# A change to a kernel

A Trainium2 kernel in Tile. Each change is traced through the code before it is run; then its result is given, and at the end why.

## The inputs

From the reference program:

~~~python
D_MODEL = 1024
BATCH = 1
SEQ = 1024
DEPTH = 1
RET_HEADS = 4
RET_DK = 128
RET_DV = 256
RET_CHUNK = 128
SWA_HEADS = 8
SWA_KV_HEADS = 2
SWA_DH = 64
WINDOW = 128
D_FF = 4 * D_MODEL
EPS = 1e-6
RET_QK = RET_HEADS * RET_DK
RET_V = RET_HEADS * RET_DV
SWA_Q = SWA_HEADS * SWA_DH
SWA_KV = SWA_KV_HEADS * SWA_DH
IN_SPLITS = (RET_QK, RET_QK, RET_V, RET_V, SWA_Q, SWA_KV, SWA_KV, D_MODEL, D_MODEL)
D_IN = sum(IN_SPLITS)
SPLIT_IDX = tuple(int(i) for i in np.cumsum(IN_SPLITS)[:-1])
MIX_WIDTH = D_MODEL
POOL_WIDTH = MIX_WIDTH // 2
POOL_WINDOWS = (2, 4, 8, 16)
N_POOL_GROUPS = len(POOL_WINDOWS)
POOL_GROUP_WIDTH = POOL_WIDTH // N_POOL_GROUPS
ATTN_WIDTH = MIX_WIDTH - POOL_WIDTH
HEAD_DIM = 64
N_HEADS = ATTN_WIDTH // HEAD_DIM
IN_WIDTH = POOL_WIDTH + 3 * ATTN_WIDTH + N_HEADS
D_FF_2 = 4 * D_MODEL
BLOCK_Q = 128
LN_EPS = 1e-5
NEG_INF = -1e30
ALPHA = float((2.0 * DEPTH) ** 0.25)
BETA = float((8.0 * DEPTH) ** -0.25)
_drawn_inputs = setup_inputs
def setup_inputs(seed=0):
    out = dict(first_inputs(seed))
    for name, value in second_inputs(seed + 1).items():
        if name != "x":
            out[name + "_2"] = value
    return out
def setup_inputs(seed=0):
    import zlib
    import numpy as np
    out = dict(_drawn_inputs(seed))
    spreads = {}
    factors = {'post_mix_norm': 3.557,
     'pre_mlp_norm': 4.133,
     'post_mlp_norm': 4.521,
     'b_f_2': 4.328,
     'pool_scale_2': 3.191,
     'ln2_b_2': 2.667}
    for name, (base, spread) in spreads.items():
        noise = np.random.default_rng([zlib.crc32(name.encode()), seed]).standard_normal(out[name].shape)
        drawn = base * np.exp(spread * noise) if base else spread * noise
        out[name] = __import__('jax').numpy.asarray(drawn.astype(out[name].dtype))
    for name, factor in factors.items():
        out[name] = (out[name] * factor).astype(out[name].dtype)
    return out
~~~

## The kernel

This version passes the check below. Parts that the changes do not touch are left out, as marked.

~~~python
from contextlib import ExitStack
import numpy as np
import concourse.bass as bass
import concourse.tile as tile
from concourse import mybir
from concourse._compat import with_exitstack
F32 = mybir.dt.float32
R32 = mybir.dt.float32r
BF16 = mybir.dt.bfloat16
AF = mybir.ActivationFunctionType
ALU = mybir.AluOpType
T = 1024
D = 1024
EPS = 1e-6
LN_EPS = 1e-5
ALPHA = float(2.0 ** 0.25)
# ... lines 17 to 20 left out
BIG = 3.0e38
class Act:
    def __init__(self, pool, nk, tag, name):
        self.pool, self.nk, self.tag, self.name = pool, nk, tag, name
        self.t = {}
    def tile(self, part, th, kp):
        key = (part, th, kp)
        if key not in self.t:
            self.t[key] = self.pool.tile(
                [128, 2, 512], R32, tag=self.tag, name=f"{self.name}{part}{th}{kp}")
        return self.t[key]
    def rhs(self, part, k, th):
        return self.tile(part, th, k // 2)[:, k % 2, :]
    def lhs(self, part, k, t):
        return self.tile(part, t // 4, k // 2)[:, k % 2, (t % 4) * 128:(t % 4 + 1) * 128]
@with_exitstack
def body(ctx, tc, I, out, cfg):
    nc = tc.nc
    pool = lambda name, **kw: ctx.enter_context(tc.tile_pool(name=name, **kw))
    cp = pool("const", bufs=1)
    sp = pool("sb", bufs=1)
    pp = pool("ps", bufs=1, space=bass.MemoryType.PSUM)
    dp = pool("dr", bufs=1, space=bass.MemoryType.DRAM)
    B = cfg
    def big(tag, dt=F32, name="big", shape=(128, 1024)):
        return sp.tile(list(shape), dt, tag=tag, name=name, bufs=B[tag])
    def half(tag="e", dt=F32, name="half", shape=(128, 512)):
        return sp.tile(list(shape), dt, tag=tag, name=name, bufs=B[tag])
    def small(w=8, name="small"):
        return sp.tile([128, w], F32, tag="s", name=name, bufs=B["s"])
    def psum(tag, shape=(128, 512)):
        return pp.tile(list(shape), F32, tag=tag, name="ps_" + tag, bufs=B["ps" + tag])
    act = nc.scalar.activation
    tt = nc.vector.tensor_tensor
    stt = nc.vector.scalar_tensor_tensor
    ptt = nc.gpsimd.tensor_tensor
    dma = nc.sync.dma_start
    def copy(out, in_, scale=1.0):
        act(out, in_, AF.Copy, scale=scale)
    def load(src, n=1024, name="raw", tag="raw"):
        t = sp.tile([128, 1040 if tag == "raw" else 1024], F32, tag=tag, name=name, bufs=B[tag])
        dma(out=t[:, :n], in_=src)
        return t
    def split(dst_h, dst_l, src):
        copy(dst_h, src)
        tt(dst_l, src, dst_h.bitcast(F32), ALU.subtract)
    def weights(src, n=1024, tag="w"):
        raw = load(src, n)
        wd = 1040 if tag == "w" else 1024
        h = sp.tile([128, wd], R32, tag=tag, name="wh", bufs=B[tag])
        l = sp.tile([128, wd], R32, tag=tag, name="wl", bufs=B[tag])
# ... lines 72 to 101 stand in the diff
    upper = cp.tile([128, 128], F32, name="upper")
    vec = cp.tile([128, 128], F32, name="vec")
    junk = cp.tile([128, 512], BF16, name="junk")
    dma(out=vec, in_=I["vec"])
    NV = {}
    o = 0
    for nm, w in VEC:
        NV[nm] = vec[:, o:o + w]
        o += w
    mhalf = NV["mhalf"]
    hT = Act(sp, 8, "a", "hT")
    hT.pool = type("P", (), {"tile": lambda self, s, d, tag, name: sp.tile(s, d, tag=tag, name=name, bufs=B[tag])})()
# ... lines 114 to 122 stand in the diff
                g = NV["g_pre"][:, k:k + 1]
# ... lines 124 to 150 stand in the diff
    def ths(th):
        return slice(th * 512, (th + 1) * 512)
    def stack_q(dst):
        def ev(th, ps, scaled=True):
            q = half("e", name="q32")
            H = half("e", R32, name="qH")
            L = half("e", R32, name="qL")
            if scaled:
                tt(q, ps, Rbc[:, ths(th)], ALU.mult)
            else:
                copy(q, ps)
            split(H, L, q)
            for i in range(2):
                s = slice(i * 64, (i + 1) * 64)
                dma(out=dst[i][0:64, ths(th)].bitcast(F32), in_=H[s].bitcast(F32))
                dma(out=dst[i][64:128, ths(th)].bitcast(F32), in_=L[s].bitcast(F32))
        return ev
    def stack_k(dst_h, dst_l):
        def ev(th, ps, scaled=True):
            q = half("e", name="k32")
            H = half("e", R32, name="kH")
            L = half("e", R32, name="kL")
            if scaled:
                tt(q, ps, Rbc[:, ths(th)], ALU.mult)
            else:
                copy(q, ps)
            split(H, L, q)
            for i in range(2):
                s = slice(i * 64, (i + 1) * 64)
                for o in (0, 64):
# ... lines 181 to 239 stand in the diff
    ms_d = [dp.tile([128, T], F32, name=f"ms{m}") for m in range(8)]
    def gate(src, m, dst):
        def ev(th, ps):
# ... lines 243 to 256 stand in the diff
    nc.vector.tensor_scalar(nsink, NV["sinks"], -1.0, None, ALU.mult)
    wA = I["w_in_a"]
    kh = [big("a", R32, "kh") for _ in range(2)]
    kl = [big("a", R32, "kl") for _ in range(2)]
    VVs = [big("a", R32, "VV", (128, 8, 128)) for _ in range(2)]
    ev_k = stack_k(kh, kl)
# ... lines 263 to 266 left out
    def ev_v(th, ps):
        v = half("e", name="v32")
        tt(v, ps, Rbc[:, ths(th)], ALU.mult)
        pt = psum("x", (128, 4, 128))
        for j in range(4):
            nc.tensor.transpose(pt[:, j, :], v[:, j * 128:(j + 1) * 128], ident)
        for g in range(2):
            V = VVs[g][:, 4 * th:4 * th + 4, :]
            split(V[:, :, 0:64], V[:, :, 64:128], pt[:, :, g * 64:(g + 1) * 64])
    for th in range(2):
        unit_half(wk, hT, th, 8, 0, ev_k)
        unit_half(wv, hT, th, 8, 0, ev_v)
    def q_units(g):
        qs = [big("a", R32, "qs") for _ in range(4)]
# ... lines 281 to 297 stand in the diff
        z = load(zs_d[m], name="zs", tag="t")
        act(z[:, :1024], z[:, :1024], AF.Sigmoid)
        def ev(th, ps):
            y = half("e", name="ys")
            tt(y, ps, z[:, ths(th)], ALU.mult)
            dma(out=ms_d[m][:, ths(th)], in_=y)
        for th in range(2):
# ... lines 305 to 327 stand in the diff
            pt = psum("x", (128, 4, 128))
            ps = psum("x", (128, 4, 128))
            for j in range(4):
                c = slice((4 * gq + j) * 128, (4 * gq + j + 1) * 128)
                nc.tensor.transpose(pt[:, j, :], kT[:, c], ident)
            for j in range(4):
                c = slice((4 * gq + j) * 128, (4 * gq + j + 1) * 128)
                nc.tensor.matmul(ps[:, j, :], lhsT=kT[:, c], rhs=qT[:, c], start=True, stop=True)
            kd.append(half("pt", name="kd", shape=(128, 4, 128)))
            copy(kd[-1], pt, scale=NV["ret_kd"][:, h:h + 1])
# ... lines 338 to 354 stand in the diff
                else:
                    nc.vector.tensor_copy(s2, kv)
                s = s2
            st = small(8, "bn")
            mv = small(8, "mv")
            nc.vector.bn_stats(st[:, 0:6], o)
            nc.vector.bn_aggr(mv[:, 0:2], st[:, 0:6])
            tt(mv[:, 2:3], mv[:, 1:2], NV["ret_eps"][:, h:h + 1], ALU.add)
            rsqrt(mv[:, 3:4], mv[:, 2:3])
# ... lines 364 to 379 stand in the diff
        act(z[:, :1024], z[:, :1024], AF.Sigmoid)
        ys = load(ms_d[m], name="ysl", tag="t")
        def ev(th, ps):
            y = half("e", name="yr")
            tt(y, ps, z[:, ths(th)], ALU.mult)
            ptt(y, y, ys[:, ths(th)], ALU.add)
            split(mT.rhs(0, m, th), mT.rhs(1, m, th), y)
        unit_a(I["w_ret_out"][m], retT, ev)
    def out_rows(wsrc):
        return [weights(wsrc[k * 128:(k + 1) * 128, :], tag="t" if k < 3 else "a") for k in range(8)]
    def natural(a, ws, t, ks):
        res = []
        for hf in range(2):
            ps = psum("m")
            mm3(ps, [([a.lhs(0, k, t), a.lhs(1, k, t)], [p[:, ths(hf)] for p in w])
                     for k, w in zip(ks, ws)])
            res.append(ps)
        return res
# ... lines 398 to 403 left out
    def to_act(a, t, halves_of):
        th, o = t // 4, (t % 4) * 128
        for kp in range(4):
            pt = psum("x", (128, 2, 256))
            for kk in range(2):
                for j in range(2):
                    k = 2 * kp + kk
                    nc.tensor.transpose(pt[:, kk, j * 128:(j + 1) * 128],
                                        halves_of[j][k // 4][:, (k % 4) * 128:(k % 4 + 1) * 128], ident)
            split(a.tile(0, th, kp)[:, :, o:o + 256], a.tile(1, th, kp)[:, :, o:o + 256], pt)
    def gain(name):
        t = big("gain", name=name)
        dma(out=t, in_=I[name].partition_broadcast(128))
        return t
    x1_d = [dp.tile([128, D], F32, name=f"x1{t}") for t in range(8)]
    x2_d = [dp.tile([128, D], F32, name=f"x2{t}") for t in range(8)]
    ws = out_rows(I["w_out"])
    g1, g2 = gain("post_mix_norm"), gain("pre_mlp_norm")
    h2T = new_act(8, "h2T")
# ... lines 423 to 436 stand in the diff
        rs = mean_rsqrt(q, EPS)
# ... lines 438 to 447 stand in the diff
            def ev_of(k):
                def ev(th, ps):
                    rl = half("e", name="relu")
                    act(rl, ps, AF.Relu)
                    H, L = uT.rhs(0, k, th), uT.rhs(1, k, th)
                    act(H, rl, AF.Square)
# ... lines 454 to 456 left out
            if g == 0:
                wu = [weights(w_up[k]) for k in range(3)]
                for th in range(2):
                    for k in range(3):
                        unit_half(wu[k], a, th, 8, 0, ev_of(k))
                unit_a(w_up[3], a, ev_of(3))
            else:
                for k in range(4):
                    unit_a(w_up[4 * g + k], a, ev_of(k))
# ... lines 466 to 471 stand in the diff
                    for hf in range(2):
                        tt(acc[t][:, ths(hf)], ps[hf], acc[t][:, ths(hf)], ALU.add)
                if g == 7:
                    final(t, acc[t])
    def first1(t, ps):
        acc = big("a", name="acc")
        for hf in range(2):
            copy(acc[:, ths(hf)], ps[hf])
        return acc
    x2T = new_act(8, "x2T")
    pend = []
# ... lines 483 to 500 stand in the diff
        def ev(t, ps):
# ... lines 502 to 508 stand in the diff
        bp = half("h", name="lsb", shape=(128, 4, 64))
        y, mn, s, z = (ap[:, i, :] for i in range(4))
        q, pre = bp[:, 0, :], bp[:, 1, :]
        f = F.rearrange("p t h -> p (t h)")
        stt(y, f, -1.0, f, ALU.mult, ALU.max)
        act(y, y, AF.Exp, scale=-1.0)
# ... lines 515 to 527 left out
        ones = half("e", name="ones2", shape=(128, 128))
        nc.vector.memset(ones, 1.0)
        ps = psum("x")
        nc.tensor.matmul(ps[:, :64], lhsT=upper, rhs=mn, start=True, stop=False)
        nc.tensor.matmul(ps[:, :64], lhsT=ones, rhs=pre, start=False, stop=True)
        copy(y, ps[:, :64], scale=-8.0)
        ps2 = psum("x")
        nc.tensor.transpose(ps2[:64, :128], y, ident)
        row = half("h", name="crow_sb", shape=(128, 128))
# ... lines 537 to 552 stand in the diff
        split(pw[:, 0, :], pw[:, 1, :], raw[:, :128])
        u = big("t", name="u")
        unit_a(wA2[8 + g], x2T, lambda th, ps: copy(u[:, ths(th)], ps))
        win = 2 << g
        src = u
        for i in range(g + 1):
# ... lines 559 to 568 stand in the diff
            split(H, L, src[:, ths(th)])
            ps = psum("m")
            mm3(ps, [([pw[:, i, :] for i in range(2)], [H, L])])
# ... lines 572 to 657 stand in the diff
            nc.vector.bn_stats(st[:, 6 * hf:6 * hf + 6], zs[hf])
        mv = small(8, "lmv")
        nc.vector.bn_aggr(mv[:, 0:2], st[:, 0:12].rearrange("p (c s) -> p c s", s=6))
        nc.vector.tensor_scalar(mv[:, 2:3], mv[:, 1:2], LN_EPS, None, ALU.add)
        rsqrt(mv[:, 3:4], mv[:, 2:3])
        for hf in range(2):
            z = zs[hf]
# ... lines 665 to 690 stand in the diff
        for hf in range(2):
            stt(acc[:, ths(hf)], xr[:, ths(hf)], ALPHA, ps[hf], ALU.mult, ALU.add)
        return acc
    gb = []
    def final2(t, acc):
        if t == 0:
            gb.append(gain("ln2_g_2"))
            gb.append(gain("ln2_b_2"))
# ... lines 699 to 704 stand in the diff
def _pack_a(w):
    K, N = w.shape
    return np.ascontiguousarray(
        w.reshape(K // 128, 128, N // 128, 128).transpose(2, 1, 0, 3).reshape(N // 128, 128, K))
def _pack_b(w):
# ... lines 710 to 735 left out
def host_arrays(inp):
# ... lines 737 to 751 left out
    vg = []
# ... lines 753 to 792 left out
    I = {n: nc.dram_tensor(f"in_{n}_dram", a.shape, F32, kind="ExternalInput").ap() for n, a in arrays.items()}
# ... lines 794 to 803 left out
~~~

## The check

Each version is built for the chip and then run in the instruction-level simulator with its race detector on. The run must end, and the outputs must be finite and agree with the reference within bounds. A version can fail by a data race, a semaphore race, a deadlock, NaN or inf, wrong values, a read of memory that it has not written, or a refusal by the build. The simulator fills memory that was never written with NaN and refuses most reads of bytes that still belong to an earlier tile. Tile gives a tile its slot at its first write; tiles of one tag take their slots in the order in which the code first writes them, while other ready work may be reordered; a deadlock over slots is found when the kernel is built.

## Change 1, to the kernel above

~~~diff
--- before.py
+++ after.py
@@ -72,30 +72,64 @@
         split(h[:, :n], l[:, :n], raw[:, :n])
         return h, l
     PASSES = ((0, 0), (0, 1), (1, 0))
-    def mm3(ps, terms):
+    def mm3_steps(ps, terms):
         n = 3 * len(terms)
         i = 0
         for L, R in terms:
             for a, b in PASSES:
                 nc.tensor.matmul(ps, lhsT=L[a], rhs=R[b], start=i == 0, stop=i == n - 1)
                 i += 1
-    def unit_half(w, a, th, nk, off, evict):
+            yield 3
+    def run(steps):
+        for _ in steps:
+            pass
+    def mm3(ps, terms):
+        run(mm3_steps(ps, terms))
+    def half_steps(w, a, th, nk, off, evict):
         ps = psum("m")
-        mm3(ps, [([p[:, off + k * 128:off + (k + 1) * 128] for p in w],
-                  [a.rhs(0, k, th), a.rhs(1, k, th)]) for k in range(nk)])
+        yield from mm3_steps(ps, [([p[:, off + k * 128:off + (k + 1) * 128] for p in w],
+                                   [a.rhs(0, k, th), a.rhs(1, k, th)]) for k in range(nk)])
         evict(th, ps)
-    def unit_a(src, a, evict, nk=8):
+    def unit_half(*args):
+        run(half_steps(*args))
+    def a_steps(src, a, evict, nk=8):
         w = weights(src, nk * 128)
         for th in range(2):
-            unit_half(w, a, th, nk, 0, evict)
-    def unit_b(srcs, a, evict, n):
+            yield from half_steps(w, a, th, nk, 0, evict)
+    def unit_a(*args):
+        run(a_steps(*args))
+    def b_steps(srcs, a, evict, n):
         ws = [weights(s, 4 * n) for s in srcs]
         for t in range(8):
             ps = psum("m")
-            mm3(ps[:, :n], [([a.lhs(0, k, t), a.lhs(1, k, t)],
-                             [p[:, (k % 4) * n:(k % 4 + 1) * n] for p in ws[k // 4]])
-                            for k in range(8)])
+            yield from mm3_steps(ps[:, :n], [([a.lhs(0, k, t), a.lhs(1, k, t)],
+                                              [p[:, (k % 4) * n:(k % 4 + 1) * n] for p in ws[k // 4]])
+                                             for k in range(8)])
             evict(t, ps)
+    def unit_b(*args):
+        run(b_steps(*args))
+    class Filler:
+        def __init__(self):
+            self.q = []
+            self.credit = 0.0
+        def add(self, *steps):
+            self.q.extend(steps)
+        def __call__(self, n):
+            self.credit += n
+            while self.credit > 0 and self.q:
+                try:
+                    self.credit -= next(self.q[0])
+                except StopIteration:
+                    self.q.pop(0)
+            if not self.q:
+                self.credit = 0.0
+        def finish(self, steps):
+            while any(s is steps for s in self.q):
+                self(3)
+        def drain(self):
+            while self.q:
+                self(3)
+    fill = Filler()
     def rsqrt(dst, src):
         ptt(dst, src, mhalf[:, 0:1].to_broadcast(list(dst.shape)), ALU.pow)
     ident = cp.tile([128, 128], F32, name="ident")
@@ -114,9 +148,10 @@
     APOOL = hT.pool
     def new_act(nk, name):
         return Act(APOOL, nk, "a", name)
+    ssq = [big("a", name="ssq", shape=(128, 2, 512)) for _ in range(2)]
     def load_xT(th):
         for kp in range(4):
-            raw = load(I["xT"][th, kp], name="xTraw")
+            raw = load(I["xT"][th, kp], name="xTraw", tag="a")
             h, l = hT.tile(0, th, kp), hT.tile(1, th, kp)
             for j in range(2):
                 k = 2 * kp + j
@@ -124,27 +159,33 @@
                 s = raw[:, j * 512:(j + 1) * 512]
                 copy(h[:, j, :], s, scale=g)
                 stt(l[:, j, :], s, g, h[:, j, :].bitcast(F32), ALU.mult, ALU.subtract)
+            S = ssq[th].rearrange("p j t -> p (j t)")
+            if kp == 0:
+                act(S, raw, AF.Square)
+            else:
+                act(raw, raw, AF.Square)
+                ptt(S, S, raw, ALU.add)
     r = cp.tile([128, 8], F32, name="r")
-    ss = small(16, "ss")
     Rbc = big("gain", name="Rbc")
     def sumsq(dst, src_halves):
         for i, s in enumerate(src_halves):
             act(junk, s, AF.Square, accum_out=dst[:, i:i + 1])
     def load_r():
-        for t in range(8):
-            raw = load(I["x"][t * 128:(t + 1) * 128, :], name="xraw")
-            sumsq(ss[:, 2 * t:2 * t + 2], [raw[:, 0:512], raw[:, 512:1024]])
-        ms = small()
-        s2 = ss.rearrange("p (t h) -> p t h", h=2)
-        tt(ms, s2[:, :, 0], s2[:, :, 1], ALU.add)
-        nc.vector.tensor_scalar(ms, ms, 1.0 / D, EPS, ALU.mult, ALU.add)
-        rsqrt(r, ms)
         ones = half("e", name="ones", shape=(128, 128))
         nc.vector.memset(ones, 1.0)
         for th in range(2):
+            S = ssq[th]
+            tt(S[:, 0, :], S[:, 0, :], S[:, 1, :], ALU.add)
             ps = psum("x")
             for j in range(4):
-                dg = half("e", name="dg", shape=(128, 128))
+                nc.tensor.matmul(ps[:, j:j + 1], lhsT=S[:, 0, j * 128:(j + 1) * 128], rhs=ones[:, 0:1],
+                                 start=True, stop=True)
+            rt = r[:, 4 * th:4 * th + 4]
+            nc.vector.tensor_scalar(rt, ps[:, 0:4], 1.0 / D, EPS, ALU.mult, ALU.add)
+            rsqrt(rt, rt)
+            ps = psum("x")
+            for j in range(4):
+                dg = half("h", name="dg", shape=(128, 128))
                 nc.vector.tensor_scalar(dg, ident, r[:, 4 * th + j:4 * th + j + 1], None, ALU.mult)
                 nc.tensor.matmul(ps[:, j * 128:(j + 1) * 128], lhsT=ones, rhs=dg, start=True, stop=True)
             copy(Rbc[:, th * 512:(th + 1) * 512], ps)
@@ -181,59 +222,58 @@
                     dma(out=dst_h[i][o:o + 64, ths(th)].bitcast(F32), in_=H[s].bitcast(F32))
                     dma(out=dst_l[i][o:o + 64, ths(th)].bitcast(F32), in_=L[s].bitcast(F32))
         return ev
-    swa_d = [[dp.tile([128, T], F32, name=f"swa{p}{k}") for k in range(4)] for p in range(2)]
-    def store_heads(dst, o2, heads, cols):
+    swa_d = [[dp.tile([256, T], F32, name=f"swa{p}{g}") for g in range(2)] for p in range(2)]
+    def store_heads(dst, o2, cols):
         for p in range(2):
-            for j, hd in enumerate(heads):
-                dma(out=dst[p][hd // 2][(hd % 2) * 64:(hd % 2 + 1) * 64, cols],
-                    in_=o2[p * 64:(p + 1) * 64, j, :])
-    def swa_attention(g, qs, kh, kl, VV):
-        bias = big("gain", name="bias")
-        dma(out=bias, in_=I["swa_bias"][g])
+            dma(out=dst[p][:, cols].rearrange("(h d) i -> d h i", d=64), in_=o2[p * 64:(p + 1) * 64])
+    def swa_scores(g, n, bias, qs, kh, kl):
+        W = 256 if n else 128
+        j0 = (n - 1) * 128 if n else 0
         b3 = bias.rearrange("p (r j) -> p r j", r=4)
-        for n in range(8):
-            W = 256 if n else 128
-            j0 = (n - 1) * 128 if n else 0
-            p = big("t", name="p", shape=(128, 4, 256))
-            st = small(16, "st")
-            for rr in range(2):
-                ps = psum("x")
-                for j in range(2):
-                    q = qs[2 * rr + j][:, n * 128:(n + 1) * 128]
-                    o = ps[:, j * 256:j * 256 + W]
-                    nc.tensor.matmul(o, lhsT=q, rhs=kh[:, j0:j0 + W], start=True, stop=False)
-                    nc.tensor.matmul(o, lhsT=q, rhs=kl[:, j0:j0 + W], start=False, stop=True)
-                    h = 2 * rr + j
-                    nc.vector.tensor_tensor_reduce(
-                        out=p[:, h, :W], in0=o, in1=b3[:, h, 256 - W:], scale=-0.125,
-                        scalar=nsink[:, 4 * g + h:4 * g + h + 1], op0=ALU.add, op1=ALU.min,
-                        accum_out=st[:, h:h + 1])
+        p = big("t", name="p", shape=(128, 4, 256))
+        st = small(16, "st")
+        for rr in range(2):
+            ps = psum("x")
+            for j in range(2):
+                q = qs[2 * rr + j][:, n * 128:(n + 1) * 128]
+                o = ps[:, j * 256:j * 256 + W]
+                nc.tensor.matmul(o, lhsT=q, rhs=kh[:, j0:j0 + W], start=True, stop=False)
+                nc.tensor.matmul(o, lhsT=q, rhs=kl[:, j0:j0 + W], start=False, stop=True)
+                h = 2 * rr + j
+                nc.vector.tensor_tensor_reduce(
+                    out=p[:, h, :W], in0=o, in1=b3[:, h, 256 - W:], scale=-0.125,
+                    scalar=nsink[:, 4 * g + h:4 * g + h + 1], op0=ALU.add, op1=ALU.min,
+                    accum_out=st[:, h:h + 1])
+        for h in range(4):
+            act(p[:, h, :W], p[:, h, :W], AF.Exp, bias=st[:, h:h + 1], scale=-1.0,
+                accum_out=st[:, 4 + h:5 + h])
+        es = small(8, "es")
+        tt(es[:, 0:4], st[:, 0:4], nsink[:, 4 * g:4 * g + 4], ALU.subtract)
+        act(es[:, 0:4], es[:, 0:4], AF.Exp)
+        tt(es[:, 0:4], es[:, 0:4], st[:, 4:8], ALU.add)
+        nc.vector.reciprocal(es[:, 4:8], es[:, 0:4])
+        for h in range(4):
+            nc.vector.tensor_scalar(p[:, h, :W], p[:, h, :W], es[:, 4 + h:5 + h], None, ALU.mult)
+        return p, j0, W // 128
+    def swa_values(g, n, VV, p, j0, nb):
+        pts = []
+        for b in range(nb):
+            pt = psum("x")
             for h in range(4):
-                act(p[:, h, :W], p[:, h, :W], AF.Exp, bias=st[:, h:h + 1], scale=-1.0,
-                    accum_out=st[:, 4 + h:5 + h])
-            es = small(8, "es")
-            tt(es[:, 0:4], st[:, 0:4], nsink[:, 4 * g:4 * g + 4], ALU.subtract)
-            act(es[:, 0:4], es[:, 0:4], AF.Exp)
-            tt(es[:, 0:4], es[:, 0:4], st[:, 4:8], ALU.add)
-            nc.vector.reciprocal(es[:, 4:8], es[:, 0:4])
-            ptt(p[:, :, :W], p[:, :, :W],
-                es[:, 4:8].rearrange("p (h o) -> p h o", o=1).to_broadcast([128, 4, W]), ALU.mult)
-            nb = W // 128
-            o2 = psum("x")
-            i = 0
-            for b in range(nb):
-                pt = psum("x")
-                for h in range(4):
-                    nc.tensor.transpose(pt[:, h * 128:(h + 1) * 128], p[:, h, b * 128:(b + 1) * 128], ident)
-                H = half("pt", R32, name="PTh")
-                L = half("pt", R32, name="PTl")
-                split(H, L, pt)
-                v = VV[:, j0 // 128 + b, :]
-                nc.tensor.matmul(o2, lhsT=v, rhs=H, start=b == 0, stop=False)
-                nc.tensor.matmul(o2, lhsT=v, rhs=L, start=False, stop=b == nb - 1)
-            os = half("pt", name="os", shape=(128, 4, 128))
-            copy(os.rearrange("p r i -> p (r i)"), o2)
-            store_heads(swa_d, os, range(4 * g, 4 * g + 4), slice(n * 128, (n + 1) * 128))
+                nc.tensor.transpose(pt[:, h * 128:(h + 1) * 128], p[:, h, b * 128:(b + 1) * 128], ident)
+            H = half("pt", R32, name="PTh")
+            L = half("pt", R32, name="PTl")
+            split(H, L, pt)
+            pts.append((H, L))
+            fill(SC)
+        o2 = psum("x")
+        for b, (H, L) in enumerate(pts):
+            v = VV[:, j0 // 128 + b, :]
+            nc.tensor.matmul(o2, lhsT=v, rhs=H, start=b == 0, stop=False)
+            nc.tensor.matmul(o2, lhsT=v, rhs=L, start=False, stop=b == nb - 1)
+        os = half("pt", name="os", shape=(128, 4, 128))
+        copy(os.rearrange("p r i -> p (r i)"), o2)
+        store_heads([swa_d[p][g] for p in range(2)], os, slice(n * 128, (n + 1) * 128))
     nsink = cp.tile([128, 8], F32, name="nsink")
     zr_d = [dp.tile([128, T], F32, name=f"zr{m}") for m in range(8)]
     zs_d = [dp.tile([128, T], F32, name=f"zs{m}") for m in range(8)]
@@ -243,14 +283,40 @@
             z = half("e", name="z")
             tt(z, ps, Rbc[:, ths(th)], ALU.mult)
             dma(out=dst[m][:, ths(th)], in_=z)
-        unit_a(src, hT, ev)
-    def act_from_dram(a, k, tiles):
-        raws = [load(t, name="rel") for t in tiles]
-        s = raws[0][:, :1024]
-        if len(raws) == 2:
-            tt(s, s, raws[1][:, :1024], ALU.add)
+        return a_steps(src, hT, ev)
+    def act_from_dram(a, k, summands, tag="e"):
         for th in range(2):
-            split(a.rhs(0, k, th), a.rhs(1, k, th), s[:, ths(th)])
+            ts = []
+            for tiles in summands:
+                t = half(tag, name="rel")
+                o = 0
+                for x in tiles:
+                    n = x.shape[0]
+                    dma(out=t[o:o + n, :], in_=x[:, ths(th)])
+                    o += n
+                ts.append(t)
+            if len(ts) == 2:
+                tt(ts[0], ts[0], ts[1], ALU.add)
+            split(a.rhs(0, k, th), a.rhs(1, k, th), ts[0])
+    def head_qk(h):
+        qT = big("t", name="qT")
+        kT = big("t", name="kT")
+        for i, dst in enumerate((qT, kT)):
+            unit_a(wA[14 + 2 * h + i], hT,
+                   lambda th, ps: tt(dst[:, ths(th)], ps, Rbc[:, ths(th)], ALU.mult))
+        return qT, kT
+    def head_vg(h):
+        v = [big("t", name="v", shape=(128, 4, 256)) for _ in range(2)]
+        sg = [big("t", name="sg", shape=(128, 4, 256)) for _ in range(2)]
+        def ev_v(t, ps):
+            copy(v[t // 4][:, t % 4, :], ps[:, :256], scale=r[:, t:t + 1])
+        def ev_g(t, ps):
+            s = half("h", name="sig", shape=(128, 256))
+            act(s, ps[:, :256], AF.Sigmoid, scale=r[:, t:t + 1])
+            stt(sg[t // 4][:, t % 4, :], ps[:, :256], r[:, t:t + 1], s, ALU.mult, ALU.mult)
+        unit_b(I["w_in_b"][2 * h], hT, ev_v, 256)
+        unit_b(I["w_in_b"][2 * h + 1], hT, ev_g, 256)
+        return v, sg
     load_xT(0)
     dma(out=ident, in_=I["ident"])
     dma(out=upper, in_=I["upper"])
@@ -281,17 +347,49 @@
         for j in range(2):
             unit_a(wA[2 + 2 * g + j], hT, stack_q(qs[2 * j:2 * j + 2]))
         return qs
-    qs = q_units(0)
-    swa_attention(0, qs, kh[0], kl[0], VVs[0])
-    qs = q_units(1)
-    for m in range(4):
-        gate(wA[6 + m], m, zs_d)
-    swa_attention(1, qs, kh[1], kl[1], VVs[1])
-    for m in range(4, 8):
-        gate(wA[6 + m], m, zs_d)
+    def q_steps(g, qs):
+        for j in range(2):
+            yield from a_steps(wA[2 + 2 * g + j], hT, stack_q(qs[2 * j:2 * j + 2]))
+    def new_qs():
+        return [big("a", R32, "qs") for _ in range(4)]
+    qs = [new_qs(), None]
+    run(q_steps(0, qs[0]))
+    def swa_bias(g):
+        bias = big("gain", name="bias")
+        dma(out=bias, in_=I["swa_bias"][g])
+        return bias
+    items = [(g, n) for g in range(2) for n in range(8)]
+    bias = [swa_bias(0), None]
+    state = {}
+    def scores(i):
+        if i >= len(items):
+            return
+        g, n = items[i]
+        if bias[g] is None:
+            bias[g] = swa_bias(g)
+        state[i] = swa_scores(g, n, bias[g], qs[g], kh[g], kl[g])
+    scores(0)
+    qs[1] = new_qs()
+    q1 = q_steps(1, qs[1])
+    fill.add(q1, *[gate(wA[6 + m], m, zs_d) for m in range(8)])
+    fill(18)
+    scores(1)
     swaT = new_act(4, "swaT")
-    for k in range(4):
-        act_from_dram(swaT, k, [swa_d[0][k], swa_d[1][k]])
+    def load_swa(g):
+        for k in range(2):
+            act_from_dram(swaT, 2 * g + k, [[swa_d[p][g][k * 128:(k + 1) * 128, :]] for p in range(2)])
+    for i, (g, n) in enumerate(items):
+        fill(SA)
+        if i == 6:
+            fill.finish(q1)
+        scores(i + 2)
+        fill(SB)
+        swa_values(g, n, VVs[g], *state.pop(i))
+        if i == 10:
+            load_swa(0)
+    load_swa(1)
+    fill.drain()
+    qk0 = head_qk(0)
     for m in range(8):
         if m % 2 == 0:
             w = weights(I["w_swa_out"][m // 2])
@@ -305,23 +403,6 @@
             unit_half(w, swaT, th, 4, (m % 2) * 512, ev)
     retT = new_act(8, "retT")
     gamma = 1.0 - np.exp2(-5.0 - np.arange(RET_H))
-    def head_proj(h):
-        qT = big("t", name="qT")
-        kT = big("t", name="kT")
-        for i, dst in enumerate((qT, kT)):
-            unit_a(wA[14 + 2 * h + i], hT,
-                   lambda th, ps: tt(dst[:, ths(th)], ps, Rbc[:, ths(th)], ALU.mult))
-        v = [big("t", name="v", shape=(128, 4, 256)) for _ in range(2)]
-        sg = [big("t", name="sg", shape=(128, 4, 256)) for _ in range(2)]
-        def ev_v(t, ps):
-            copy(v[t // 4][:, t % 4, :], ps[:, :256], scale=r[:, t:t + 1])
-        def ev_g(t, ps):
-            s = half("h", name="sig", shape=(128, 256))
-            act(s, ps[:, :256], AF.Sigmoid, scale=r[:, t:t + 1])
-            stt(sg[t // 4][:, t % 4, :], ps[:, :256], r[:, t:t + 1], s, ALU.mult, ALU.mult)
-        unit_b(I["w_in_b"][2 * h], hT, ev_v, 256)
-        unit_b(I["w_in_b"][2 * h + 1], hT, ev_g, 256)
-        return qT, kT, v, sg
     def retention(h, qT, kT, v, sg):
         AT, kd = [], []
         for gq in range(2):
@@ -338,17 +419,27 @@
             AT.append(half("pt", name="AT", shape=(128, 4, 128)))
             stt(AT[-1], ps, NV["ret_w"][:, h:h + 1],
                 upper.rearrange("p (o i) -> p o i", o=1).to_broadcast([128, 4, 128]), ALU.mult, ALU.mult)
+        fill(RP)
         s = None
+        ys = {}
+        def finish(n):
+            pt = psum("x")[:, :256]
+            for j in range(2):
+                nc.tensor.transpose(pt[:, j * 128:(j + 1) * 128], ys[n][:, j * 128:(j + 1) * 128], ident)
+            H, L = (retT.tile(p, n // 4, h)[:, :, (n % 4) * 128:(n % 4 + 1) * 128] for p in range(2))
+            split(H, L, pt.rearrange("p (k i) -> p k i", k=2))
         for n in range(8):
             c = slice(n * 128, (n + 1) * 128)
             vn = v[n // 4][:, n % 4, :]
+            if n < 7:
+                kv = psum("x")[:, :256]
+                nc.tensor.matmul(kv, lhsT=kd[n // 4][:, n % 4, :], rhs=vn, start=True, stop=True)
             o = psum("x")[:, :256]
             nc.tensor.matmul(o, lhsT=AT[n // 4][:, n % 4, :], rhs=vn, start=True, stop=n == 0)
+            fill(RC)
             if n:
                 nc.tensor.matmul(o, lhsT=qT[:, c], rhs=s, start=False, stop=True)
             if n < 7:
-                kv = psum("x")[:, :256]
-                nc.tensor.matmul(kv, lhsT=kd[n // 4][:, n % 4, :], rhs=vn, start=True, stop=True)
                 s2 = half("h", name="state", shape=(128, 256))
                 if n:
                     stt(s2, s, float(gamma[h] ** 128), kv, ALU.mult, ALU.add)
@@ -364,16 +455,18 @@
             y = half("h", name="ret_y", shape=(128, 256))
             stt(y, o, mv[:, 0:1], sg[n // 4][:, n % 4, :], ALU.subtract, ALU.mult)
             copy(y, y, scale=mv[:, 3:4])
-            pt = psum("x")[:, :256]
-            for j in range(2):
-                nc.tensor.transpose(pt[:, j * 128:(j + 1) * 128], y[:, j * 128:(j + 1) * 128], ident)
-            H, L = (retT.tile(p, n // 4, h)[:, :, (n % 4) * 128:(n % 4 + 1) * 128] for p in range(2))
-            split(H, L, pt.rearrange("p (k i) -> p k i", k=2))
+            ys[n] = y
+            fill(RC)
+            if n:
+                finish(n - 1)
+        fill(RC)
+        finish(7)
     for h in range(RET_H):
-        hp = head_proj(h)
-        retention(h, *hp)
-        for m in (2 * h, 2 * h + 1):
-            gate(wA[22 + m], m, zr_d)
+        qk = head_qk(h) if h else qk0
+        vg = head_vg(h)
+        fill.add(*[gate(wA[22 + m], m, zr_d) for m in (2 * h, 2 * h + 1)])
+        retention(h, *qk, *vg)
+        fill.drain()
     mT = new_act(8, "mT")
     for m in range(8):
         z = load(zr_d[m], name="zr", tag="t")
@@ -423,14 +516,16 @@
     prev = []
     for t in range(8):
         ps = natural(mT, ws, t, range(8))
-        xr = load(I["x"][t * 128:(t + 1) * 128, :], name="xres")
+        if t in (3, 5, 7):
+            to_act(h2T, t - 3, prev[t - 3:t - 1])
+        xr = load(I["x"][t * 128:(t + 1) * 128, :], name="xres", tag="t")
         q = small()
         sumsq(q, ps)
         rs = mean_rsqrt(q, EPS)
         xs = [half("e" if t % 2 else "pt", name="x1") for _ in range(2)]
         for hf in range(2):
             stt(xs[hf], ps[hf], rs, g1[:, ths(hf)], ALU.mult, ALU.mult)
-            ptt(xs[hf], xs[hf], xr[:, ths(hf)], ALU.add)
+            (ptt if t < 6 else tt)(xs[hf], xs[hf], xr[:, ths(hf)], ALU.add)
             dma(out=x1_d[t][:, ths(hf)], in_=xs[hf])
         q = small()
         sumsq(q, xs)
@@ -438,10 +533,8 @@
         for hf in range(2):
             stt(xs[hf], xs[hf], rs, g2[:, ths(hf)], ALU.mult, ALU.mult)
         prev.append(xs)
-        if len(prev) == 2:
-            to_act(h2T, t - 1, prev)
-            prev = []
-    def mlp(a, w_up, w_dn, first, final):
+    to_act(h2T, 6, prev[6:8])
+    def mlp(a, w_up, w_dn, first, final, late=lambda t: None):
         acc = [None] * 8
         for g in range(8):
             uT = new_act(4, "uT")
@@ -466,6 +559,8 @@
             ws = [weights(w_dn[(4 * g + k) * 128:(4 * g + k + 1) * 128, :], tag="t" if k < 3 else "w") for k in range(4)]
             for t in range(8):
                 ps = natural(uT, ws, t, range(4))
+                if g == 7:
+                    late(t)
                 if g == 0:
                     acc[t] = first(t, ps)
                 else:
@@ -483,18 +578,21 @@
     def final1(t, acc):
         if t == 0:
             pend.append(gain("post_mlp_norm"))
-        xr = load(x1_d[t], name="x1r")
+        xr = load(x1_d[t], name="x1r", tag="t")
         hv = [acc[:, ths(0)], acc[:, ths(1)]]
         q = small()
         sumsq(q, hv)
         rs = mean_rsqrt(q, EPS)
         stt(acc, acc, rs, pend[0], ALU.mult, ALU.mult)
-        ptt(acc, acc, xr[:, :1024], ALU.add)
+        (ptt if t < 6 else tt)(acc, acc, xr[:, :1024], ALU.add)
         dma(out=x2_d[t], in_=acc)
         pend.append(hv)
-        if t % 2:
-            to_act(x2T, t - 1, pend[-2:])
-    mlp(h2T, I["w_up"], I["w_down"], first1, final1)
+        if t == 7:
+            to_act(x2T, 6, pend[7:9])
+    def late1(t):
+        if t in (3, 5, 7):
+            to_act(x2T, t - 3, pend[t - 2:t])
+    mlp(h2T, I["w_up"], I["w_down"], first1, final1, late1)
     VV = [[big("a", R32, "VV2", (128, 2, 4, 128)) for _ in range(4)] for _ in range(2)]
     F = cp.tile([128, 8, 8], F32, name="F")
     def unit_v(b):
@@ -502,7 +600,7 @@
             V = VV[b][t // 2][:, t % 2]
             split(V[:, :, 0:64], V[:, :, 64:128], ps[:, 0:256].rearrange("p (h d) -> p h d", h=4))
             tt(F[:, t, 4 * b:4 * b + 4], ps[:, 256:260], NV["b_f"][:, 4 * b:4 * b + 4], ALU.add)
-        unit_b(I["w_in2_b"][b], x2T, ev, 260)
+        return b_steps(I["w_in2_b"][b], x2T, ev, 260)
     crow_d = dp.tile([64, 128], F32, name="crow")
     def decay_sums():
         ap = half("h", name="lsa", shape=(128, 4, 64))
@@ -537,16 +635,12 @@
         copy(row[:64, :], ps2[:64, :128])
         dma(out=crow_d, in_=row[:64, :])
     wA2 = I["w_in2_a"]
-    def qk_pair(m):
-        qs = [big("a", R32, "qs2") for _ in range(2)]
-        kh = [big("a", R32, "kh2") for _ in range(2)]
-        kl = [big("a", R32, "kl2") for _ in range(2)]
+    def qk_steps(m, qs, kh, kl):
         eq, ek = stack_q(qs), stack_k(kh, kl)
-        unit_a(wA2[2 * m], x2T, lambda th, ps: eq(th, ps, False))
-        unit_a(wA2[2 * m + 1], x2T, lambda th, ps: ek(th, ps, False))
-        return qs, kh, kl
+        yield from a_steps(wA2[2 * m], x2T, lambda th, ps: eq(th, ps, False))
+        yield from a_steps(wA2[2 * m + 1], x2T, lambda th, ps: ek(th, ps, False))
     pool_d = [dp.tile([128, T], F32, name=f"pool{g}") for g in range(4)]
-    att_d = [[dp.tile([128, T], F32, name=f"att{p}{k}") for k in range(4)] for p in range(2)]
+    att_d = [[dp.tile([64, T], F32, name=f"att{p}{h}") for h in range(8)] for p in range(2)]
     def pool_unit(g):
         raw = load(I["pool_w"][g], 128)
         pw = half("h", R32, name="poolw", shape=(128, 2, 128))
@@ -559,10 +653,12 @@
             st = 1 << i
             dst = big("t", name="win")
             ptt(dst[:, st:], src[:, st:], src[:, :T - st], ALU.add)
-            nc.vector.tensor_copy(dst[:, :st], src[:, :st])
+            nc.gpsimd.tensor_copy(dst[:, :st], src[:, :st])
             src = dst
         tt(src[:, :16], src[:, :16], NV["pool_fix"][:, 16 * g:16 * g + 16], ALU.mult)
         stt(src, src, 1.0 / win, u, ALU.mult, ALU.subtract)
+        return src, pw
+    def pool_mix(g, src, pw):
         for th in range(2):
             H = half("e", R32, name="dh")
             L = half("e", R32, name="dl")
@@ -572,86 +668,143 @@
             o = half("e", name="po")
             copy(o, ps, scale=NV["pool_scale"][:, g:g + 1])
             dma(out=pool_d[g][:, ths(th)], in_=o)
-    cmask = [None, None]
-    def att_head(h, q, kh, kl):
+    def att_bias(h):
         cb = big("gain", name="cb", shape=(128, 8, 128))
         dma(out=cb, in_=crow_d.rearrange("(t h) j -> h t j", h=8)[h].partition_broadcast(128))
-        cbf = cb.rearrange("p t j -> p (t j)")
-        if cmask[0] is None:
-            idr = cp.tile([128, 128], R32, name="identr")
-            copy(idr, ident)
-            mr = cp.tile([128, 128], R32, name="maskr")
-            raw = load(I["causal"], 128)
-            copy(mr, raw[:, :128])
-            cmask[0], cmask[1] = idr, mr
-        for a in range(4):
-            ps_ = []
-            st = small(16, "st2")
-            for ii in range(2):
-                i = 2 * a + ii
-                W = (i + 1) * 128
-                p = big("t", name="p2")
-                qi = q[:, i * 128:(i + 1) * 128]
-                prev = BIG
-                for c0 in range(0, W, 512):
-                    cw = min(512, W - c0)
-                    s = psum("x")
-                    diag = c0 + cw == W
-                    nc.tensor.matmul(s[:, :cw], lhsT=qi, rhs=kh[:, c0:c0 + cw], start=True, stop=False)
-                    nc.tensor.matmul(s[:, :cw], lhsT=qi, rhs=kl[:, c0:c0 + cw], start=False, stop=not diag)
-                    if diag:
-                        nc.tensor.matmul(s[:, cw - 128:cw], lhsT=cmask[0], rhs=cmask[1], start=False, stop=True)
-                    nm = st[:, 4 * ii + c0 // 512:4 * ii + c0 // 512 + 1]
-                    nc.vector.tensor_tensor_reduce(
-                        out=p[:, c0:c0 + cw], in0=s[:, :cw], in1=cbf[:, c0:c0 + cw], scale=-0.125,
-                        scalar=prev, op0=ALU.add, op1=ALU.min, accum_out=nm)
-                    prev = nm
-                act(p[:, :W], p[:, :W], AF.Exp, bias=prev, scale=-1.0, accum_out=st[:, 8 + ii:9 + ii])
-                ps_.append(p)
-            nc.vector.reciprocal(st[:, 10:12], st[:, 8:10])
-            for ii in range(2):
-                W = (2 * a + ii + 1) * 128
-                ptt(ps_[ii][:, :W], ps_[ii][:, :W], st[:, 10 + ii:11 + ii].to_broadcast([128, W]), ALU.mult)
-            o2 = psum("x")
-            for jp in range(a + 1):
-                blocks = [(0, 0), (0, 1), (1, 0), (1, 1)] if jp < a else [(0, 0), (0, 1), (1, 1)]
-                pt = psum("x")
-                for s_, (jj, ii) in enumerate(blocks):
-                    j = 2 * jp + jj
-                    nc.tensor.transpose(pt[:, s_ * 128:(s_ + 1) * 128], ps_[ii][:, j * 128:(j + 1) * 128], ident)
-                n = len(blocks) * 128
-                H = half("pt", R32, name="PTh2")
-                L = half("pt", R32, name="PTl2")
-                split(H[:, :n], L[:, :n], pt[:, :n])
-                for jj in range(2):
-                    j = 2 * jp + jj
-                    v = VV[h // 4][j // 2][:, j % 2, h % 4, :]
-                    oc = o2[:, 0:256] if (jp < a or jj == 0) else o2[:, 128:256]
-                    pc = slice(jj * 256, min(jj * 256 + 256, n))
-                    for P_ in (H, L):
-                        nc.tensor.matmul(oc, lhsT=v, rhs=P_[:, pc], start=j == 0 and P_ is H,
-                                         stop=j == 2 * a + 1 and P_ is L)
-            os = half("pt", name="os2", shape=(128, 1, 256))
-            copy(os[:, 0, :], o2[:, :256])
-            store_heads(att_d, os, [h], slice(a * 256, (a + 1) * 256))
-    unit_v(0)
-    unit_v(1)
+        return cb.rearrange("p t j -> p (t j)")
+    def att_scores(a, cb, q, kh, kl):
+        ps_ = []
+        st = small(16, "st2")
+        for ii in range(2):
+            i = 2 * a + ii
+            W = (i + 1) * 128
+            p = big("t", name="p2")
+            qi = q[:, i * 128:(i + 1) * 128]
+            prev = BIG
+            for c0 in range(0, W, 512):
+                cw = min(512, W - c0)
+                s = psum("x")
+                diag = c0 + cw == W
+                nc.tensor.matmul(s[:, :cw], lhsT=qi, rhs=kh[:, c0:c0 + cw], start=True, stop=False)
+                nc.tensor.matmul(s[:, :cw], lhsT=qi, rhs=kl[:, c0:c0 + cw], start=False, stop=not diag)
+                if diag:
+                    nc.tensor.matmul(s[:, cw - 128:cw], lhsT=identr, rhs=maskr, start=False, stop=True)
+                nm = st[:, 4 * ii + c0 // 512:4 * ii + c0 // 512 + 1]
+                nc.vector.tensor_tensor_reduce(
+                    out=p[:, c0:c0 + cw], in0=s[:, :cw], in1=cb[:, c0:c0 + cw], scale=-0.125,
+                    scalar=prev, op0=ALU.add, op1=ALU.min, accum_out=nm)
+                prev = nm
+            act(p[:, :W], p[:, :W], AF.Exp, bias=prev, scale=-1.0, accum_out=st[:, 8 + ii:9 + ii])
+            ps_.append(p)
+        nc.vector.reciprocal(st[:, 10:12], st[:, 8:10])
+        for ii in range(2):
+            W = (2 * a + ii + 1) * 128
+            nc.vector.tensor_scalar(ps_[ii][:, :W], ps_[ii][:, :W], st[:, 10 + ii:11 + ii], None, ALU.mult)
+        return ps_
+    def att_values(h, a, ps_):
+        o2 = psum("x")
+        def pv(jp, n, H, L):
+            for jj in range(2):
+                j = 2 * jp + jj
+                v = VV[h // 4][j // 2][:, j % 2, h % 4, :]
+                oc = o2[:, 0:256] if (jp < a or jj == 0) else o2[:, 128:256]
+                pc = slice(jj * 256, min(jj * 256 + 256, n))
+                for P_ in (H, L):
+                    nc.tensor.matmul(oc, lhsT=v, rhs=P_[:, pc], start=j == 0 and P_ is H,
+                                     stop=j == 2 * a + 1 and P_ is L)
+        pend = None
+        for jp in range(a + 1):
+            blocks = [(0, 0), (0, 1), (1, 0), (1, 1)] if jp < a else [(0, 0), (0, 1), (1, 1)]
+            pt = psum("x")
+            for s_, (jj, ii) in enumerate(blocks):
+                j = 2 * jp + jj
+                nc.tensor.transpose(pt[:, s_ * 128:(s_ + 1) * 128], ps_[ii][:, j * 128:(j + 1) * 128], ident)
+            n = len(blocks) * 128
+            H = half("pt", R32, name="PTh2")
+            L = half("pt", R32, name="PTl2")
+            split(H[:, :n], L[:, :n], pt[:, :n])
+            fill(FB[h // 2])
+            if pend:
+                pv(*pend)
+            pend = (jp, n, H, L)
+        fill(FA[h // 2])
+        pv(*pend)
+        os = half("pt", name="os2", shape=(128, 1, 256))
+        copy(os[:, 0, :], o2[:, :256])
+        store_heads([att_d[p][h] for p in range(2)], os, slice(a * 256, (a + 1) * 256))
+    identr = cp.tile([128, 128], R32, name="identr")
+    copy(identr, ident)
+    maskr = cp.tile([128, 128], R32, name="maskr")
+    raw = load(I["causal"], 128)
+    copy(maskr, raw[:, :128])
+    def new_qk():
+        return tuple([big("a", R32, nm) for _ in range(2)] for nm in ("qs2", "kh2", "kl2"))
+    run(unit_v(0))
+    u0 = pool_unit(0)
+    u3 = pool_unit(3)
+    run(unit_v(1))
     decay_sums()
-    nxt = qk_pair(0)
-    extra = {0: [0], 1: [], 2: [], 3: [1, 2, 3]}
-    for m in range(4):
-        qs, kh, kl = nxt
-        for i in range(2):
-            att_head(2 * m + i, qs[i], kh[i], kl[i])
-        if m < 3:
-            nxt = qk_pair(m + 1)
-        for g in extra[m]:
-            pool_unit(g)
+    pool_mix(0, *u0)
+    u2 = pool_unit(2)
+    pool_mix(3, *u3)
+    u1 = pool_unit(1)
+    pool_mix(2, *u2)
+    qk = [new_qk()]
+    run(qk_steps(0, *qk[0]))
+    pool_mix(1, *u1)
     catT = new_act(8, "catT")
-    for k in range(4):
-        act_from_dram(catT, k, [pool_d[k]])
-    for k in range(4):
-        act_from_dram(catT, 4 + k, [att_d[0][k], att_d[1][k]])
+    part = []
+    rows2 = {}
+    def out_row(wsrc, k, tag):
+        return weights(wsrc[k * 128:(k + 1) * 128, :], tag=tag)
+    def part_steps():
+        for k in range(NP):
+            act_from_dram(catT, k, [[pool_d[k]]])
+        ws = [out_row(I["w_out_2"], k, "w") for k in range(NP)]
+        for t in range(8):
+            xr = load(x2_d[t], name="x2r")
+            part.append(big("a", name="part"))
+            for hf in range(2):
+                ps = psum("m")
+                yield from mm3_steps(ps, [([catT.lhs(0, k, t), catT.lhs(1, k, t)],
+                                           [p[:, ths(hf)] for p in ws[k]]) for k in range(NP)])
+                stt(part[t][:, ths(hf)], xr[:, ths(hf)], ALPHA, ps, ALU.mult, ALU.add)
+    def att_load(k):
+        act_from_dram(catT, 4 + k, [att_d[p][2 * k:2 * k + 2] for p in range(2)])
+    items = [(m, i, a) for m in range(4) for i in range(2) for a in AORD]
+    state = {}
+    cbs = {}
+    def scores(n):
+        if n >= len(items):
+            return
+        m, i, a = items[n]
+        h = 2 * m + i
+        if h not in cbs:
+            cbs[h] = att_bias(h)
+        qs, kh, kl = qk[m]
+        state[n] = att_scores(a, cbs[h], qs[i], kh[i], kl[i])
+    scores(0)
+    scores(1)
+    for n, (m, i, a) in enumerate(items):
+        if n % 8 == 0:
+            if m < 3:
+                qk.append(new_qk())
+                nxt = qk_steps(m + 1, *qk[m + 1])
+                fill.add(nxt)
+            if m == 3:
+                fill.add(part_steps())
+                att_load(0)
+                att_load(1)
+        if n == 27:
+            att_load(2)
+        fill(FA[m])
+        if n % 8 == 6:
+            fill.finish(nxt)
+        scores(n + 2)
+        fill(FA[m])
+        att_values(2 * m + i, a, state.pop(n))
+    att_load(3)
+    fill.drain()
     def layer_norm(zs, g, b, full=None):
         st = small(16, "lst")
         for hf in range(2):
@@ -665,26 +818,27 @@
             nc.vector.tensor_scalar(z, z, mv[:, 0:1], mv[:, 3:4], ALU.subtract, ALU.mult)
             ptt(z, z, g[:, ths(hf)], ALU.mult)
             ptt(z, z, b[:, ths(hf)], ALU.add)
-    ws = out_rows(I["w_out_2"])
+    for k in range(NP, 4):
+        act_from_dram(catT, k, [[pool_d[k]]])
+    ws = [out_row(I["w_out_2"], k, "t" if 4 <= k < 7 else "a") for k in range(NP, 8)]
     lg, lb = gain("ln1_g_2"), gain("ln1_b_2")
     x3T = new_act(8, "x3T")
     accs = []
     prev = []
     for t in range(8):
-        ps = natural(catT, ws, t, range(8))
-        xr = load(x2_d[t], name="x2r")
+        ps = natural(catT, ws, t, range(NP, 8))
+        if t in (3, 5, 7):
+            to_act(x3T, t - 3, prev[t - 3:t - 1])
         zs = [half("e" if t % 2 else "pt", name="z1") for _ in range(2)]
         for hf in range(2):
-            stt(zs[hf], xr[:, ths(hf)], ALPHA, ps[hf], ALU.mult, ALU.add)
+            tt(zs[hf], ps[hf], part[t][:, ths(hf)], ALU.add)
         layer_norm(zs, lg, lb)
         x3 = dp.tile([128, D], F32, name=f"x3{t}")
         for hf in range(2):
             dma(out=x3[:, ths(hf)], in_=zs[hf])
         accs.append(x3)
         prev.append(zs)
-        if len(prev) == 2:
-            to_act(x3T, t - 1, prev)
-            prev = []
+    to_act(x3T, 6, prev[6:8])
     def first2(t, ps):
         acc = big("a", name="acc2")
         xr = load(accs[t], name="x3r")
@@ -699,6 +853,12 @@
         layer_norm([acc[:, ths(0)], acc[:, ths(1)]], *gb)
         dma(out=out[t * 128:(t + 1) * 128, :], in_=acc)
     mlp(x3T, I["w_mlp1"], I["w_mlp2"], first2, final2)
+AORD = (3, 2, 1, 0)
+NP = 3
+FA = (2.6, 2.6, 2.6, 3.2)
+FB = FA
+SA, SB, SC = 8, 6, 8
+RP, RC = 12, 4.5
 VEC = [("g_pre", 8), ("sinks", 8), ("b_f", 8), ("pool_scale", 4), ("ret_w", 4), ("ret_kd", 4),
        ("ret_eps", 4), ("mhalf", 1), ("pool_fix", 64)]
 CFG = {"a": 32, "t": 7, "e": 4, "pt": 4, "h": 4, "raw": 2, "w": 6, "gain": 2, "s": 20, "psm": 4, "psx": 4}
~~~

### Trace

1. Diff, in order.
 - `mm3`, `unit_half`, `unit_a`, `unit_b` become generators plus `run`; `Filler` added (PSUM "m", tags "w", "raw").
 - `ssq`: two "a" tiles; `xTraw` moves to tag "a"; `load_r` now uses `ssq`, PSUM "x", and `dg` in "h".
 - SWA split into `swa_scores`/`swa_values`; `swa_d` is [256,T]; store by rearrange; the Pool multiply becomes `tensor_scalar`.
 - `gate` returns steps; `act_from_dram` takes summands in "e"; `head_qk`/`head_vg`.
 - SWA loop pipelined two items ahead with fill.
 - Retention: `finish(n-1)` deferred, fill added.
 - `to_act` delayed in three places; `xres` and `x1r` move to "t".
 - Second attention split and pipelined; `pool_unit`/`pool_mix`; `part` accumulates output rows 0..2 early.
 - Constants; CFG unchanged (a 32, t 7, e 4, pt 4, h 4, raw 2, w 6, gain 2).

2. Generators. `a_steps` calls `weights` at its first `next`, and `half_steps` runs `evict(th, ps)` after the 8th yield. Could a group left open in a bank be spoiled by other matmuls between its steps? The Trainium skill's PSUM page says a first matmul clears bits over its own bank and quadrants. `psum("m")` and `psum("x")` are separate one-bank tiles, 4+4=8 banks, so an interleaved start touches another bank. Closed. `Filler.finish` loops until the named generator leaves `q`; for m=3 `nxt` is already gone, so it is a no-op.

3. `load_r`. `S` gets `act(S, raw, AF.Square)` at kp=0, then `ptt(S, S, raw)` for kp 1..3; `raw` is squared in place only after `copy` and `stt` have read it. `tt(S[:,0,:], ..., S[:,1,:])` joins the halves, and the matmul with `ones[:, 0:1]` sums partitions, giving token sums in `ps[:, j:j+1]`. Four starts in one bank: each clears bits, not data, and none accumulates, so columns 0..3 keep their sums. `rt` is [128,4]; the second `ps` is a new tile. Is `ssq[1]` written before it is read? That needs `load_xT(1)` before `load_r()`; those calls stand in the omitted lines 263 to 266, so this order is not visible.

4. Tag "a" in the first part. hT 16, kh/kl/VV 6, qs[0] 4, qs[1] 4 = 30; `ssq` and xTraw are dead by then. At i=10 `load_swa(0)` writes 4 tiles (kp 0), with group 0's kh, kl, VV and qs dead: 16+3+4+4=27. `load_swa(1)` brings at most 31. Fits.

5. Order of q: does `scores(8)` read qs[1] before it is written? It is called at i=6, after `fill.finish(q1)`. `swa_bias(1)` is also made there; "gain" holds Rbc, and bias[0] was last read by `scores(7)` at i=5. Closed.

6. SWA tags. "t": p for i, i+1, i+2 = 3 of 7. "pt": two (H, L) pairs = 4; `os` is written after the last read of all four. `store_heads`: `dst[:, cols]` viewed as [64,4,128] against `o2[p*64:(p+1)*64]` [64,4,128]; row h*64+d, and `load_swa` maps rows k*128 to index 2g+k, the same head pair as before. With n=0 only `:128` of p is written and read (nb=1).

7. Retention. "t": qT, kT, v×2, sg×2 = 6, and the swa-out `z` loads come when only qT and kT are live. "h": s, s2, y(n-1), y(n) = 4 at most; s is dead after the state `stt`, so s2 at n+1 has a slot. "pt": kd 2, AT 2, and nothing in fill asks for pt. "a": hT 16 + retT 16 = 32, swaT dead. The gates are drained before `zr_d` is read.

8. Delayed `to_act`. out_rows: 6 in "t", 10 in "a"; with mT 16 that is 26. At t=3, `natural` of t=0..3 has finished with mT's th=0 tiles (8), so h2T's 8 fit. `xres` takes the seventh "t". xs: t=0,2 in pt, t=1,3 in e; t=4 reuses t=0's after the `to_act` at t=3. `prev[t-3:t-1]` gives 0,1 / 2,3 / 4,5, then 6,7. In `late1`, `pend[0]` is the gain, so `pend[t-2:t]` at t=3 is rows 0,1; at t=7 rows 4,5; then `pend[7:9]`. x2T's 16 replace h2T's 16, dead after the g=7 up pass; acc 8 + uT 8 + 16 = 32.

9. Pool phase, "h": pw0 and pw3 are held during `decay_sums`, which takes lsa, lsb and `crow_sb`: a fifth. Deadlock? Printed after the transpose of `y` there is no further use of `ap`, so lsa frees before `row` is written. Lines 515 to 527 are hidden and not judged.

10. Second attention, "a": x2T 16 + VV 8 + qk[m] 6 = 30, and `new_qk` wants 6 more: 36. Does it lock? Slots go at first write. Two remain: the new qs. Matmul credit for head 0: per item 5.2+2.6(a+2): 18.2+15.6+13+10.4=57.2; n=4 brings 75.4, past 72, so the first `ek` eviction falls at n=4. Old head 0's three tiles died with `scores(3)` at n=1, so kh0, kl0, kh1 fit: 16+8+3+5=32. kl1 needs a tile of old head 1, last read in `scores(7)`, written at n=5, later in the code.

11. Follow kl1. While its DMA waits, kH and kL stay in "e", and the next half can fill "e" and hold an "m" bank. `scores(5..7)` need "t" (6 of 7, freed by transposes), "x", "s", "gain", and `att_values` needs "pt"; none needs "e", "a" or "m". No first write in "a" stands between. That work may therefore be ordered ahead, old head 1 is released, and kl1 gets its slot. The new tiles' first reader, `scores(8)`, comes after `scores(7)`. It stalls but closes no cycle; m=1 has the same count.

12. m=3. x2T is dead after n=22 (`finish`). VV[1] 4, qk 6, catT kp2 4, kp0 and kp1 8 = 22 at n=24; at n=27, 4+3+16 and at most 8 parts, so at most 31. `part_steps` holds all 6 "w" slots, but no other "w" user is live until `fill.drain()`. `att_load(2)` at n=27 reads heads 4,5, stored by n=23. catT k=3 shares a tile with k=2 but is another half, written before `natural(catT, ws, t, range(NP, 8))`.

13. Final stage: catT 16 + part 8 + ws 4 = 28 in "a", 6 in "t"; x3T's 8 at t=3 come after catT th=0 died. Rows 0..2 are in `part` with ALPHA·x2, rows 3..7 in `natural`, summed once. `tensor_scalar` replacing the Pool multiply is SBUF to SBUF; the Pool `tensor_copy` on `dst[:, :st]` is also SBUF only, as the Trainium skill requires since GpSimd has no PSUM access.

14. Weighing. The riskiest new access is the write of kl1 into a 33rd "a" tile; it is closed by `scores(7)` depending on nothing that waits for it. Remaining doubt lies in the unseen order around `load_r`. No printed line shows a fault; the forecast is a pass.

Verdict before the run: it passes the check (chance of passing: 76 in 100).

### Result

The version passed the check.

## Why change 1 passed

A near version deadlocked:

~~~text
DeadlockException: Deadlock detected!
Tile ln2_g_2_20206 (needed by I-20207, InstDMACopy from kernel.py::502) is waiting for a slot of tag 'gain' of pool 'sb' (bufs=2); all of that tag's slots are held by ln1_b_2_15672, ln1_g_2_15670.
Tile ps_m_15778 (needed by I-15779, InstMatmult from kernel.py::80) is waiting for a slot of tag 'm' of pool 'ps' (bufs=4); all of that tag's slots are held by ps_m_15674, ps_m_15690, ps_m_15726, ps_m_15742.
Tile wl_15661 (needed by I-15663, InstTensorTensor from kernel.py::66) is waiting for a slot of tag 't' of pool 'sb' (bufs=7); all of that tag's slots are held by wh_15642, wh_15648, wh_15654, wh_15660, wl_15643, wl_15649, wl_15655.
[cut]
~~~

From that version to this one:

~~~diff
--- before.py
+++ after.py
@@ -124,6 +124,10 @@
             if not self.q:
                 self.credit = 0.0
+        def finish(self, steps):
+            while any(s is steps for s in self.q):
+                self(3)
         def drain(self):
-            self(1 << 30)
+            while self.q:
+                self(3)
     fill = Filler()
     def rsqrt(dst, src):
@@ -367,5 +371,6 @@
     scores(0)
     qs[1] = new_qs()
-    fill.add(q_steps(1, qs[1]), *[gate(wA[6 + m], m, zs_d) for m in range(8)])
+    q1 = q_steps(1, qs[1])
+    fill.add(q1, *[gate(wA[6 + m], m, zs_d) for m in range(8)])
     fill(18)
     scores(1)
@@ -376,4 +381,6 @@
     for i, (g, n) in enumerate(items):
         fill(SA)
+        if i == 6:
+            fill.finish(q1)
         scores(i + 2)
         fill(SB)
@@ -783,5 +790,6 @@
             if m < 3:
                 qk.append(new_qk())
-                fill.add(qk_steps(m + 1, *qk[m + 1]))
+                nxt = qk_steps(m + 1, *qk[m + 1])
+                fill.add(nxt)
             if m == 3:
                 fill.add(part_steps())
@@ -791,4 +799,6 @@
             att_load(2)
         fill(FA[m])
+        if n % 8 == 6:
+            fill.finish(nxt)
         scores(n + 2)
         fill(FA[m])
@@ -811,5 +821,5 @@
     for k in range(NP, 4):
         act_from_dram(catT, k, [[pool_d[k]]])
-    ws = [out_row(I["w_out_2"], k, "t" if k < 7 else "a") for k in range(NP, 8)]
+    ws = [out_row(I["w_out_2"], k, "t" if 4 <= k < 7 else "a") for k in range(NP, 8)]
     lg, lb = gain("ln1_g_2"), gain("ln1_b_2")
     x3T = new_act(8, "x3T")
@@ -846,5 +856,5 @@
 AORD = (3, 2, 1, 0)
 NP = 3
-FA = (2.2, 2.2, 2.2, 3.2)
+FA = (2.6, 2.6, 2.6, 3.2)
 FB = FA
 SA, SB, SC = 8, 6, 8
~~~

The deciding place is the last output projection, and the deciding rule comes from the code and the message. Tag "t" has 7 slots (`"t": 7`), and every row block that `weights` makes with that tag keeps `wh` and `wl` there while all eight `natural(catT, ws, t, range(NP, 8))` calls read them. With `NP = 3` the list covers k = 3 to 7. The line `"t" if 4 <= k < 7 else "a"` puts k = 4, 5, 6 in "t", 6 tiles, and k = 3 and 7 in "a", where 16 catT + 8 `part` + 4 = 28 of 32.

The near version had `"t" if k < 7`: k = 3, 4, 5, 6, so 8 tiles for 7 slots. The message shows exactly this: `wl_15661` waits for "t" while four `wh` and three `wl` hold all seven. Those seven cannot be released, because rows up to the last still read them, and no row's accumulation group can finish without the eighth. The other waits follow. The groups of the first two rows likely hold all four "m" banks, so `ps_m_15778` waits. `ln1_g_2` and `ln1_b_2` keep both "gain" slots, so `ln2_g_2_20206` waits. The earlier `out_rows` was protected by `k < 3`, which also gives 6 tiles.

On a chip. No chip run of this version is shown, and a pass in the simulator leaves that open.

The trace in hindsight. The forecast was right. Step 13 holds the deciding count, "6 in `t`" and 28 in "a", but it neither sets the 6 against the 7 slots nor treats the place as a risk; step 14 calls the write of kl1 the riskiest access instead. Step 3 (the order of `load_xT(1)` before `load_r()`) and step 9 (the fifth "h" tile in `decay_sums`) rested on left-out lines; the pass settles both for the simulator. It likewise settles the late slot for kl1 in steps 10 and 11, whose counts 57.2, 75.4 and 32 recompute.

To carry over. When a change alters which weight row blocks stay resident across a loop, recount per tag the tiles all held until the loop's last trip, two per block here, and set the sum against that tag's slot count.
